# Two-layer mixer with gated attention, pooling, differential attention and latent attention

A Trainium2 kernel in raw Bass, and a series of changes to it. Each change is traced through the code, then its result is given.

Weights stream from HBM in slots of two 128-row chunks by 512 columns, which the sync queue loads into a ring of four `raw` buffers. For each slot the scalar queue writes a rounded part into `wh`, the vector queue writes the remainder into `wl` and raises `split_done`, and the tensor queue forms each product from three matmuls that accumulate in PSUM. The stages in `STAGES` run in order; scalar and vector queues evacuate each group from `ps` and, for most stages, give its banks back through `psum_free[0]` and `psum_free[1]`. Pool computes the inverse roots of the norms, copies operands for the heads and issues a few loads and stores. The kernel places its own semaphore waits and drains, and these order the engines' accesses.

## The inputs

The reference program's inputs, by name, type and shape:

~~~text
x: float32 [1, 256, 2048]
norm_pre_w: float32 [1, 2048]
w_in: float32 [1, 2048, 16400]
mlstm_i_bias: float32 [1, 8]
mlstm_f_bias: float32 [1, 8]
qk_conv_w: float32 [1, 4, 4096]
qk_conv_b: float32 [1, 4096]
mlstm_norm_w: float32 [1, 2048]
pool_w: float32 [1, 4, 256, 256]
pool_scale: float32 [1, 1024]
w_proj_mlstm: float32 [1, 2048, 2048]
w_proj_pool: float32 [1, 1024, 2048]
w_out: float32 [1, 2048, 2048]
norm_post_w: float32 [1, 2048]
meta_tokens_2: float32 [16, 2048]
attn_norm_w_2: float32 [1, 2048]
w_in_2: float32 [1, 2048, 5952]
diff_lambda_2: float32 [1, 4, 64]
diff_subln_w_2: float32 [1, 128]
mla_q_norm_w_2: float32 [1, 512]
w_uq_2: float32 [1, 512, 1536]
mla_kv_norm_w_2: float32 [1, 256]
w_ukv_2: float32 [1, 256, 2048]
w_out_2: float32 [1, 2048, 2048]
final_norm_w_2: float32 [2048]
~~~

## The kernel

This version passes the check below. Parts that the changes do not touch are left out, as marked.

~~~python
import math
import numpy as np
import concourse.bass as bass
from concourse import mybir
F32 = mybir.dt.float32
F32R = mybir.dt.float32r
ACT = mybir.ActivationFunctionType
ALU = mybir.AluOpType
AX = mybir.AxisListType
P = 128
D = 2048
S = 256
META = 16
L2 = S + META
KC = D // P
TOK = S // P
H = 8
HD = D // H
VW = HD + 1
EPS = 1e-6
LAM0 = 0.8 - 0.6 * math.exp(-0.3 * 0)
MLA_SCALE = (128 + 64) ** -0.5
COLS = 512
SLOT_KC = 2
SLOT = SLOT_KC * COLS
RING = 4
LEAD = 3
GROUP = KC // SLOT_KC
STAGES = (
    ("QK", ("qk", "qk"), 4),
    ("V", ("v", "v"), 2),
    ("OZ", ("o", "z"), 4),
    ("UZ", ("u", "zb"), 2),
    ("MG", ("ga", "pa", "gb", "pb"), 4),
    ("WO", ("wo", "wo"), 2),
    ("CKQ", ("cq", "ckv"), 1),
    ("AK", ("ak", "ak"), 1),
    ("AV", ("av", "av"), 1),
    ("AQ", ("aq", "aq"), 1),
    ("UQ", ("uq", "uq", "ur"), 1),
    ("UKV", ("uk", "uk", "uv", "uv"), 1),
    ("G", ("g",), 4),
    ("W2", ("w2", "w2"), 2),
)
N_SLOTS = {"pb": 4, "uq": 2, "ur": 2, "uk": 1, "uv": 1}
def slots_of(kind):
    return N_SLOTS.get(kind, GROUP)
# ... lines 48 to 53 left out
FIRST, SLOTS = first_slots()
GATE_W = 32 + H
OUT_ORDER = (0, 2, 1, 3)
HIGH_AT = (("g", 4, 3, 0), ("g", 5, 3, 0), ("w2", 2, 0, 0), ("w2", 3, 0, 0))
def slot_turn(n, r):
    return n // RING if isinstance(n, int) else (n - r) // RING
def align(n):
    return n + -n % 32
# ... lines 62 to 67 left out
SMALL, SMALL_W = packed((
# ... lines 69 to 71 left out
KEYS = K0 + L2
CONST, CONST_W = packed((
    ("ident", 128), ("ones", 128), ("dmask", 384), ("inv", 64), ("rel", KEYS), ("cmask", KEYS),
    ("slope", 8), ("cos", L2), ("sin", L2), ("rot", 128)))
def build_program(nc, ctx, x, meta, w_stream, w_gates, pool_w, small_in, const_in, post_w, final_w, out):
    x1_dram = nc.dram_tensor("x1_kept", (P, TOK, D), F32, kind="Internal").ap()
    BASE = 16512
    R_X, R_C, R_Y, R_Z, R_V, R_T = 49152, 83968, 116736, 149504, 165888, 182336
    KB4 = 4096
    def sb(name, shape, dt, offset):
        return nc.alloc_sbuf_tensor_at(name, shape, dt, offset=BASE + offset)
# ... lines 83 to 145 left out
    KVP = 3 * P
# ... lines 147 to 162 left out
    ps = nc.alloc_psum_tensor("ps", [P, 8, 512], F32)
    def sm(name, a=0, n=None):
        lo, hi = SMALL[name]
        return small[:, lo + a:lo + a + (n or hi - lo - a)]
    def cn(name, a=0, n=None, p=P):
        lo, hi = CONST[name]
        return const[0:p, lo + a:lo + a + (n or hi - lo - a)]
    ident = cn("ident")
    def spread(ap, n):
        return ap.unsqueeze(2).to_broadcast([ap.shape[0], ap.shape[1], n])
# ... lines 173 to 176 left out
    def sem(name):
        if name not in sems:
            sems[name] = ctx.enter_context(nc.semaphore(name))
        return sems[name]
# ... lines 181 to 185 left out
    def wait(eng, s, v):
        if not isinstance(v, int) or v > 0:
            eng.wait_ge(s, v)
# ... lines 189 to 194 left out
    FIRST_G = group_numbers()
    def pe_group(pe, n, frees, out_at, moving, tiles, tokens, ring=0, kcs=KC, cols=COLS, before=None,
                 chunk=lambda kc: kc):
        hi, lo = moving
        for k in range(kcs // SLOT_KC):
            if before:
                before(k)
            wait(pe, split_done, n + k + 1)
            r = (ring + k) % RING
            def free(c, at):
                if k == 0 and c == 0:
                    for s, v, o in frees:
                        if o == at:
                            wait(pe, s, v)
            for c in range(SLOT_KC):
                kc = k * SLOT_KC + c
                a, z = kc == 0, kc == kcs - 1
                kc = chunk(kc)
                if tiles:
                    for m, t in enumerate(tiles):
                        o = out_at(m)
                        free(c, m)
                        pe.matmul(o, hi[:, kc, t], wh[r][:, c, 0:cols], start=a, stop=False)
                        pe.matmul(o, hi[:, kc, t], wl[r][:, c, 0:cols], start=False, stop=False)
                        last = pe.matmul(o, lo[:, kc, t], wh[r][:, c, 0:cols], start=False, stop=z)
                else:
                    two = tokens.stop - tokens.start <= S
                    for j in range(4):
                        f = slice(j * P, (j + 1) * P)
                        st = a and (j % 2 == 0 or not two)
                        free(c, j)
                        pe.matmul(out_at(j), wh[r][:, c, f], hi[:, kc, tokens], start=st, stop=False,
                                  skip_group_check=True)
                        pe.matmul(out_at(j), wh[r][:, c, f], lo[:, kc, tokens], start=False, stop=False,
                                  skip_group_check=True)
                        last = pe.matmul(out_at(j), wl[r][:, c, f], hi[:, kc, tokens], start=False, stop=z,
                                         skip_group_check=True)
            last.then_inc(slots_done, 1)
    def half_bank(parity):
        return lambda j: ps[:, 2 * parity + j // 2, (j % 2) * S:(j % 2) * S + S]
    def whole_bank(first, width=COLS):
        return lambda m: ps[:, first + m, 0:width]
    def banks(parity):
        return ps[:, 2 * parity:2 * parity + 2, :].rearrange("p b (j s) -> p (b j) s", j=2)
# ... lines 239 to 275 left out
        "sums_d", "squares", "mean", "rstd", "scale", "normed_d", "back_d", "out_d", "turned_m", "kept_m",
        "sums_m", "inverse_m", "normed_m", "back_m", "out_m")}
    s_og, s_oh, s_ol, s_fin, s_x1r, s_yn, s_ysq, s_t4, s_t5, s_t6 = (
        sem("out_gated"), sem("out_high"), sem("out_low"), sem("final_w_in"), sem("x1_back"), sem("y_summed"),
        sem("y_squares"), sem("y_mean"), sem("y_rstd"), sem("y_scaled"))
    s_one, s_pad = sem("vn_ones"), sem("pad_zeroed")
    block = ctx.enter_context(nc.Block())
    @block.sync
    def _(sp):
        for m in range(TOK):
            sp.dma_start(xn[:, m, :], x[m * P:(m + 1) * P, :]).then_inc(s_x[m], 16)
            if m == 0:
                sp.dma_start(small[:, :], small_in).then_inc(s_small, 16)
        sp.dma_start(const[:, :], const_in).then_inc(s_const, 16)
        for n in range(RING):
            sp.dma_start(raw[n][:, :, :], w_stream[n]).then_inc(raw_in[n], 16)
        sp.dma_start(wg[:, :, :], w_gates).then_inc(s_wg, 16)
        with sp.Fori(1, SLOTS // RING) as i:
            for r in range(RING):
                sp.wait_ge(split_done, i * RING + (r - RING + 1))
                sp.dma_start(raw[r][:, :, :], w_stream[bass.ds(i * RING + r, 1), :, :, :].rearrange(
                    "o p c n -> p (o c) n")).then_inc(raw_in[r], 16)
        for n in range(SLOTS - SLOTS % RING, SLOTS):
            sp.wait_ge(split_done, n - RING + 1)
            sp.dma_start(raw[n % RING][:, :, :], w_stream[n]).then_inc(raw_in[n % RING], 16)
        for c in range(4):
            m, q = c // 2, c % 2
            sp.wait_ge(s_t6, c + 1)
            sp.dma_start(out[m * P:(m + 1) * P, q * 1024:(q + 1) * 1024], yn[:, m, q * 1024:(q + 1) * 1024]).then_inc(
                s_out, 16)
        sp.wait_ge(s_xkept, 16)
        sp.wait_ge(s_out, 4 * 16)
    @block.tensor
    def _(pe):
        def turn(o, i, n=P):
            return pe.transpose(o, i, ident[0:n, 0:n])
# ... lines 312 to 319 left out
        by_feature(xn, s_xn, s_xt)
        def groups(name, i, moving, token_kinds=(), before=None):
            kinds = dict((a, b) for a, b, _ in STAGES)[name]
            per = sum(map(slots_of, kinds))
            off = 0
            for j, kind in enumerate(kinds):
                by_token = kind in token_kinds
                pe_group(pe, FIRST[name] + i * per + off,
                         [(psum_free[j % 2], FIRST_G[name] // 2 + i * (len(kinds) // 2) + j // 2, 0)],
                         whole_bank(2 * (j % 2)) if by_token else half_bank(j % 2), moving[kind],
                         [slice(m * P, (m + 1) * P) for m in range(TOK)] if by_token else None, slice(0, S),
                         kcs=slots_of(kind) * SLOT_KC, before=before and (lambda k, j=j, kind=kind: before(j, kind, k)))
                off += slots_of(kind)
        X, Y, Z = (xh, xl), (yh, yl), (zh, zl)
        def x_there(j, kind, k):
            pe.wait_ge(s_xl, (k * SLOT_KC + SLOT_KC - 1) // 4 + 1)
# ... lines 336 to 351 left out
        def head(i, j, k):
            h = i * 2 + j
            if k == 0:
                pe.wait_ge(s_kst, h * 2 + 2)
                pe.wait_ge(s_htc, h + 1)
                pe.matmul(ps[:, 4, 0:S], cn("ones", p=H), mrow[:, :], start=True, stop=True)
                for st in range(TOK):
                    w = S - st * P
                    for dt in range(2):
                        last = pe.matmul(ps[:, 5, st * S:st * S + w], kst[:, dt, st * P:(st + 1) * P],
                                         qk[:, bass.ds(h * 2 + dt, 1), st * P:S].rearrange("p o s -> p (o s)"),
                                         start=dt == 0, stop=dt == 1)
                last.then_inc(s_sc, 1)
            if k == 3:
                pe.wait_ge(s_pt, h + 1)
                for t, st in ((0, 0), (1, 0), (1, 1)):
                    lhs = pt[:, t * P:(t + 1) * P] if st == 0 else pt[:, S:S + P]
                    last = pe.matmul(ps[:, 6 + t, 0:VW], lhs, vn[:, st, bass.ds(h * VW, VW)],
                                     start=st == 0, stop=st == t)
                last.then_inc(s_num, 1)
            if k == 7:
                pe.wait_ge(s_hn, h + 1)
                for dt in range(2):
                    for m in range(TOK):
                        last = turn(ps[:, 4, dt * S + m * P:dt * S + (m + 1) * P], hn[:, m, dt * P:(dt + 1) * P])
                last.then_inc(s_ht, 1)
        pe.wait_ge(s_one, 1)
        with pe.Fori(0, 4) as i:
            groups("OZ", i, {"o": X, "z": X}, before=lambda j, kind, k: head(i, j, k))
        def mix(i, j, k):
            if j == 1 and k == 6:
                pe.wait_ge(s_pool, i + 1)
                pe.wait_ge(s_pw, 16)
                wait(pe, s_zd, i)
                for jj in range(4):
                    for cc in range(2):
                        g = jj // 2
                        last = pe.matmul(ps[:, 4 + g, (jj % 2) * S:(jj % 2) * S + S],
                                         poolw[:, (2 * i + g) * 2 + cc, (jj % 2) * P:(jj % 2) * P + P],
                                         pooled[:, 2 * g + cc, :], start=cc == 0, stop=cc == 1)
                last.then_inc(s_pmm, 1)
        for i in range(2):
            groups("UZ", i, {"u": X, "zb": X}, before=lambda j, kind, k: mix(i, j, k))
        def projected(j, kind, k):
            if kind == "pa" and k == 0:
                pe.wait_ge(s_y, 4)
            if kind == "pb" and k == 0:
                pe.wait_ge(s_zd, 2)
# ... lines 400 to 413 left out
        xtok = [slice(META, META + P), slice(META + P, L2)]
        pe.wait_ge(psum_free[0], uses[0])
        pe.wait_ge(psum_free[1], uses[1])
        pe.wait_ge(s_mtc, 1)
        pe.wait_ge(s_wosq, 4)
        by_feature(xr, s_xs, s_xt2)
        def x2_there(k):
            pe.wait_ge(s_xl2, (k * SLOT_KC + SLOT_KC - 1) // 4 + 1)
        def both():
            return [(psum_free[0], uses[0], 0), (psum_free[1], uses[1], 2)]
        def used(*parities):
            for parity in parities:
                uses[parity] += 1
        n = FIRST["CKQ"]
        pe_group(pe, n, [(psum_free[0], uses[0], 0)], whole_bank(0), X2, xtok, None, before=x2_there)
        used(0)
        pe_group(pe, n + GROUP, [(psum_free[1], uses[1], 0)], whole_bank(2, 384), X2,
                 [slice(0, P), slice(P, 2 * P), slice(L2 - P, L2)], None, cols=384)
        used(1)
        def second(stage, j, k):
            if stage == "AK" and j == 1 and k == 2:
                pe.wait_ge(s_ckn, 1)
                for c in range(3):
                    for t in (0, P, L2 - P):
                        m = min(t // P + (t % P > 0), 2)
                        last = turn(ps[:, 5 + c, t:t + P], ckvn[:, m, c * P:(c + 1) * P])
                last.then_inc(s_ckt, 1)
            if stage == "AV" and j == 0 and k == 2:
                pe.wait_ge(s_krs, 1)
                pe.wait_ge(s_ckl, 1)
                pe.matmul(ps[:, 7, 0:L2], cn("rot"), krs[:, :], start=True, stop=True).then_inc(s_krm, 1)
                pe.wait_ge(s_cqn, 1)
                for c in range(4):
                    for m in range(TOK):
                        last = turn(ps[:, 5 + c // 2, (c % 2) * S + m * P:(c % 2) * S + (m + 1) * P],
                                    cqn[:, m, c * P:(c + 1) * P])
                last.then_inc(s_cqt, 1)
            if stage == "AQ" and k == 3:
                pe.wait_ge(s_avt, j + 1)
                pe.wait_ge(s_cql, 1)
                pe.wait_ge(s_kpe, 1)
                wait(pe, s_avn, j)
                for kt in range(3):
                    w = min(P, L2 - kt * P)
                    for h in range(4):
                        last = turn(ps[0:w, 4 + kt, h * P:(h + 1) * P], avt[:, 4 * j + h, kt * P:kt * P + w])
                last.then_inc(s_avm, 1)
# ... lines 461 to 487 left out
        for j in range(2):
# ... lines 489 to 491 left out
            n += 1
        def scores(p, odd):
            pe.wait_ge(pair["queries"], p * 4 + 4)
            for c in range(2):
# ... lines 496 to 519 left out
        def back(bank, o, s):
            for m in range(TOK):
                last = turn(ps[:, bank, m * P:(m + 1) * P], o[:, m, :])
            last.then_inc(s, 1)
# ... lines 524 to 553 left out
        def gate_group(q):
            pe_group(pe, FIRST["G"] + q * GROUP, [(s_gsum, q, 0)] if not isinstance(q, int) or q else [],
                     half_bank(0), X2, None, slice(META, L2), ring=FIRST["G"] % RING,
                     before=lambda k: quarter(q * 2 + k // 4, k % 4, k // 4))
# ... lines 558 to 564 left out
            def out_there(k):
                if j == 0:
                    if k < 2:
                        quarter(H, k, 0)
                    pe.wait_ge(s_ol, k // 2 + 1)
# ... lines 570 to 608 left out
    def _(act):
        def drain():
            act.drain()
        def split(n, r):
            act.wait_ge(raw_in[r], 16 * slot_turn(n, r) + 16)
            wait(act, slots_done, n - RING + 1)
            act.activation(wh[r][:, :, :], raw[r][:, :, :], ACT.Copy).then_inc(wh_done, 1)
        act.sem_inc(s_htc, 1)
        for m in range(TOK):
            act.wait_ge(s_x[m], 16)
            act.activation(xsq[:, m, :], xn[:, m, :], ACT.Square, accum_out=stat[:, m:m + 1]).then_inc(s_ss, 1)
        for b in range(4):
            if b < LEAD:
                split(b, b)
            act.wait_ge(s_xf, b + 1)
            act.activation(xh[:, 4 * b:4 * b + 4, :], xf[b % 2][:, :, :], ACT.Copy).then_inc(s_xh, 1)
        act.wait_ge(s_wg, 16)
        act.activation(wgh[:, :, :], wg[:, :, :], ACT.Copy).then_inc(s_wgh, 1)
        def evac(kind, k, i, j, done):
            if kind == "qk":
# ... lines 629 to 641 left out
            if kind == "v" and k == 0:
                act.wait_ge(slots_done, done)
                q = i * 2 + j
                for m in range(TOK):
                    last = act.activation(
                        vn[:, m, 2 * q * VW:2 * (q + 1) * VW].rearrange("p (h d) -> p h d", h=2)[:, :, 0:HD],
                        ps[:, 2 * j + m, :].rearrange("p (h d) -> p h d", h=2), ACT.Copy)
                last.then_inc(psum_free[j], 1)
            if kind == "o" and k == 0:
                act.wait_ge(slots_done, done)
                wait(act, s_y, i)
                if isinstance(i, int):
                    act.wait_ge(s_qk, 8)
                act.activation(work[0][:, :, :], banks(0), ACT.Sigmoid).then_inc(psum_free[0], 1)
            if kind == "z" and k == 0:
                act.wait_ge(slots_done, done)
                act.activation(work[1][:, :, :], banks(1), ACT.Sigmoid).then_inc(s_sgz, 1)
            if kind == "u" and k == 0:
                act.wait_ge(slots_done, done)
                wait(act, s_pool, i)
                act.wait_ge(s_pad, 1)
                act.activation(upad[:, :, META:META + S], banks(0), ACT.Copy).then_inc(s_u, 1)
                act.drain().then_inc(psum_free[0], 1)
            if kind == "zb" and k == 0:
                act.wait_ge(slots_done, done)
# ... lines 667 to 669 left out
            if kind == "ga" and k == 0:
# ... lines 671 to 674 left out
                act.activation(work[0][:, :, :], banks(0), ACT.Sigmoid).then_inc(s_ga, 1)
                act.drain().then_inc(psum_free[0], 1)
            if kind == "gb" and k == 0:
                act.wait_ge(slots_done, done)
                act.activation(work[1][:, :, :], banks(0), ACT.Sigmoid).then_inc(s_gb, 1)
                act.drain().then_inc(psum_free[0], 1)
            if kind == "wo" and k == 0:
                act.wait_ge(slots_done, done)
                act.wait_ge(s_m, 4)
                q = i * 2 + j
                for m in range(TOK):
                    last = act.activation(ps[:, 4 + m, :], ps[:, 2 * j + m, :], ACT.Square,
                                          accum_out=stat[:, 12 + 4 * m + q:13 + 4 * m + q])
                    drain()
                act.drain().then_inc(s_wosq, 1)
            if kind == "ckv" and k == 0:
                act.wait_ge(slots_done, done)
                act.activation(ckvn[:, :, :], ps[:, 2:5, 0:384], ACT.Copy)
                act.drain().then_inc(psum_free[1], 1)
                for m in range(3):
                    act.activation(sqs[:, 0:S], ckvn[:, m, 0:S], ACT.Square, accum_out=stat[:, 30 + m:31 + m])
                    drain()
                act.drain().then_inc(s_cks, 1)
            if kind == "cq" and k == 0:
                act.wait_ge(slots_done, done)
                act.activation(cqn[:, :, :], ps[:, 0:2, :], ACT.Copy)
                act.drain().then_inc(psum_free[0], 1)
                for m in range(TOK):
                    act.activation(sqs[:, :], cqn[:, m, :], ACT.Square, accum_out=stat[:, 36 + m:37 + m])
                    drain()
                act.drain().then_inc(s_cqs, 1)
            if kind in ("ak", "av", "uk") and k == 0:
                act.wait_ge(slots_done, done)
                to = {"ak": ak, "av": avt, "uk": kn}[kind]
                for b in range(2):
                    act.activation(to[:, 4 * j + 2 * b:4 * j + 2 * b + 2, :], ps[:, 2 * b:2 * b + 2, 0:L2], ACT.Copy)
                    act.drain().then_inc(psum_free[b], 1)
                if kind == "av":
                    act.sem_inc(s_avt, 1)
            if kind in ("aq", "uq") and k == 0:
                act.wait_ge(slots_done, done)
                to = aq if kind == "aq" else qn
                act.activation(to[:, 4 * j:4 * j + 4, :], banks(j), ACT.Copy).then_inc(psum_free[j], 1)
            if kind == "ur" and k == 0:
                act.wait_ge(slots_done, done)
                act.activation(work[1][:, :, :], banks(0), ACT.Copy)
                act.drain().then_inc(psum_free[0], 1)
                act.sem_inc(s_qpr, 1)
            if kind == "uv" and k == 0:
                act.wait_ge(slots_done, done)
                c = slice((j - 2) * COLS, (j - 1) * COLS)
                act.activation(vbn[:, 0:2, c], ps[:, 0:2, :], ACT.Copy)
                act.drain().then_inc(psum_free[0], 1)
                act.activation(vbn[0:META, 2, c], ps[0:META, 2, :], ACT.Copy)
                act.drain().then_inc(psum_free[1], 1)
            if kind == "g" and k == 2:
                act.wait_ge(s_gsum, i + 1)
# ... lines 732 to 741 left out
        def exps(parts, p, s):
            for x_, bias, total, scale in parts:
                act.activation(x_, x_, ACT.Exp, bias=bias, scale=scale, accum_out=total)
            act.drain().then_inc(s, 1)
        def quarter(p, k, odd):
            first = p if isinstance(p, int) else 2
            here = not isinstance(p, int) or p < H
            b, b1 = 64 + 40 * odd, 64 + 40 * (1 - odd)
            def keep(s, t):
                act.wait_ge(t, p + 1)
                act.activation(wt[:, :], ps[:, 5, 0:384], ACT.Copy)
                act.activation(wts[:, :], ps[0:META, 6, 0:S], ACT.Copy)
                act.drain().then_inc(s, 1)
# ... lines 755 to 790 left out
        def attend(kind, k, i, j):
# ... lines 792 to 803 left out
            for turn, b in enumerate(OUT_ORDER):
                if isinstance(i, int) and (kind, k, i, j) == HIGH_AT[turn]:
                    act.wait_ge(s_og, turn + 1)
                    act.activation(oh[:, 4 * b:4 * b + 4, :], gates[:, 4 * b:4 * b + 4, :], ACT.Copy).then_inc(s_oh, 1)
            if kind == "v" and i == 1 and j == 0 and k == 2:
                act.wait_ge(s_grow, 1)
# ... lines 810 to 818 left out
            if kind in ("o", "z"):
# ... lines 820 to 829 left out
                if k == 7:
                    act.wait_ge(s_ht, h + 1)
                    wait(act, s_y, i)
                    act.activation(work[3][:, 2 * j:2 * j + 2, :],
                                   ps[:, 4, :].rearrange("p (a s) -> p a s", a=2), ACT.Copy).then_inc(s_htc, 1)
        def between():
            for c in range(4):
# ... lines 837 to 840 left out
            for b in range(4):
                act.wait_ge(s_xf2, b + 1)
                act.activation(x2h[:, 4 * b:4 * b + 4, META:L2], x2f[b % 2][:, :, :], ACT.Copy).then_inc(s_xh2, 1)
        run(act, split, evac, attend, {"CKQ": between})
    @block.vector
    def _(dve):
        tt, ts, stt = dve.tensor_tensor, dve.tensor_scalar, dve.scalar_tensor_tensor
        def drain():
            dve.drain()
        def split(n, r):
            dve.wait_ge(wh_done, n + 1)
            tt(wl[r][:, :, :], raw[r][:, :, :], wh[r][:, :, :].bitcast(F32), ALU.subtract).then_inc(split_done, 1)
        dve.wait_ge(s_ss, 1)
        for m in range(TOK):
            dve.wait_ge(s_ss, m + 1)
            ts(stat[:, m:m + 1], stat[:, m:m + 1], 1.0 / D, EPS, ALU.mult, ALU.add).then_inc(s_ms, 1)
        dve.wait_ge(s_const, 16)
        for m in range(TOK):
            dve.wait_ge(s_rstd, m + 1)
            ts(diag[:, m, :], ident, stat[:, 2 + m:3 + m], None, ALU.mult).then_inc(s_xn, 1)
        dve.wait_ge(s_small, 16)
        def x_low(b):
            dve.wait_ge(s_xh, b + 1)
            tt(xl[:, 4 * b:4 * b + 4, :], xf[b % 2][:, :, :], xh[:, 4 * b:4 * b + 4, :].bitcast(F32),
               ALU.subtract).then_inc(s_xl, 1)
        for b in range(4):
            dve.wait_ge(s_xt, b + 1)
            if b >= 2:
                dve.wait_ge(s_xl, b - 1)
            w = sm("norm_pre", 4 * b, 4)
            tt(xf[b % 2][:, :, :], ps[:, 2 * b:2 * b + 2, :].rearrange("p b (j s) -> p (b j) s", j=2), spread(w, S),
               ALU.mult).then_inc(s_xf, 1)
            if b >= 1:
                x_low(b - 1)
            if b < LEAD:
                split(b, b)
        x_low(3)
        dve.wait_ge(s_wgh, 1)
        tt(wgl[:, :, :], wg[:, :, :], wgh[:, :, :].bitcast(F32), ALU.subtract).then_inc(s_wgl, 1)
        def split_high_low(hi, lo, src, s):
            dve.tensor_copy(hi, src)
            drain()
            tt(lo, src, hi.bitcast(F32), ALU.subtract).then_inc(s, 1)
        def evac(kind, k, i, j, done):
            if kind == "qk":
                q = i * 2 + j
                if k < 3:
# ... lines 888 to 894 left out
                    if k == 2:
                        last.then_inc(psum_free[j], 1)
                        dve.drain().then_inc(s_conv, 1)
                    else:
# ... lines 899 to 902 left out
            if kind == "z":
                t = work[2]
                if k == 1:
                    dve.wait_ge(s_sgz, i + 1)
                    tt(t[:, :, :], banks(1), work[1][:, :, :], ALU.mult).then_inc(psum_free[1], 1)
                    drain()
                if k == 2:
# ... lines 910 to 946 left out
            if kind == "zb":
                t = work[2]
                if k == 1:
                    dve.wait_ge(s_zsg, i + 1)
                    tt(t[:, :, :], banks(1), work[1][:, :, :], ALU.mult).then_inc(psum_free[1], 1)
                    drain()
                if k == 2:
# ... lines 954 to 961 left out
            if kind == "pa" and k == 0:
                dve.wait_ge(slots_done, done)
                dve.wait_ge(s_ga, i + 1)
                tt(work[2][:, :, :], banks(1), work[0][:, :, :], ALU.mult).then_inc(psum_free[1], 1)
            if kind == "pb":
                if k == 0:
                    dve.wait_ge(slots_done, done)
                    dve.wait_ge(s_gb, i + 1)
                    tt(work[3][:, :, :], banks(1), work[1][:, :, :], ALU.mult).then_inc(psum_free[1], 1)
                    drain()
                if k == 1:
                    tt(work[2][:, :, :], work[2][:, :, :], work[3][:, :, :], ALU.add)
                    drain()
                if k == 2:
                    split_high_low(mh[:, bass.ds(i * 4, 4), :], ml[:, bass.ds(i * 4, 4), :], work[2][:, :, :], s_m)
                    drain()
            if kind == "wo" and k == 1:
                q = i * 2 + j
                dve.wait_ge(s_wosq, q + 1)
                if q == 3:
                    dve.tensor_reduce(stat[:, 20:22], stat[:, 12:20].rearrange("p (m q) -> p m q", m=2), AX.X, ALU.add)
                    drain()
                    ts(stat[:, 20:22], stat[:, 20:22], 1.0 / D, EPS, ALU.mult, ALU.add).then_inc(s_t1, 1)
                dve.wait_ge(s_post, 16)
                c = slice(q * COLS, (q + 1) * COLS)
                tt(on[:, :, c], ps[:, 2 * j:2 * j + 2, :],
                   postw[:, c].unsqueeze(1).to_broadcast([P, TOK, COLS]), ALU.mult).then_inc(psum_free[j], 1)
            if kind == "ckv":
                if k == 2:
                    dve.wait_ge(s_cks, 1)
                    ts(stat[:, 30:33], stat[:, 30:33], 1.0 / S, EPS, ALU.mult, ALU.add).then_inc(s_ckm, 1)
                if k == 4:
                    dve.wait_ge(s_ckr, 1)
                    for m in range(3):
                        ts(ckvn[:, m, 0:S], ckvn[:, m, 0:S], stat[:, 33 + m:34 + m], None, ALU.mult)
                    dve.drain().then_inc(s_ckn, 1)
            if kind == "cq":
                if k == 2:
                    dve.wait_ge(s_cqs, 1)
                    ts(stat[:, 36:38], stat[:, 36:38], 1.0 / COLS, EPS, ALU.mult, ALU.add).then_inc(s_cqm, 1)
                if k == 4:
                    dve.wait_ge(s_cqr, 1)
# ... lines 1004 to 1020 left out
        def quarter(p, k, odd):
# ... lines 1022 to 1025 left out
            if k == 0:
# ... lines 1027 to 1030 left out
                if here:
                    dve.wait_ge(pair["scores_d"], p + 1)
                    for c in range(2):
                        stt(out=sbd[:, c, :], in0=cn("rel"), scalar=const[:, bass.ds(CONST["slope"][0] + p, 1)],
                            in1=ps[:, 2 + c, 0:KEYS], op0=ALU.mult, op1=ALU.add)
                    drain()
                    for t, (lo, w) in enumerate(segs):
                        dve.tensor_reduce(stat[:, b + 2 * t:b + 2 * t + 2], sbd[:, :, lo:lo + w], AX.X, ALU.max)
                    drain()
                    ts(stat[:, b + 4:b + 8], stat[:, b:b + 4], -0.125, None, ALU.mult).then_inc(pair["max_d"], 1)
            if k == 1:
                if here:
                    dve.wait_ge(pair["exp_d"], p + 1)
                    dve.reciprocal(stat[:, b + 12:b + 16], stat[:, b + 8:b + 12])
                    drain()
                    pairs = stat[:, b + 8:b + 16].rearrange("p (a t c) -> p a t c", a=2, t=2)
                    stt(out=stat[:, b + 16:b + 18], in0=pairs[:, 1, :, 1], scalar=stat[:, 42:43],
                        in1=pairs[:, 0, :, 0], op0=ALU.mult, op1=ALU.mult)
                    drain()
                    for t, (lo, w) in enumerate(segs):
                        stt(out=wmix[:, lo:lo + w], in0=sbd[:, 1, lo:lo + w], scalar=stat[:, b + 16 + t:b + 17 + t],
                            in1=sbd[:, 0, lo:lo + w], op0=ALU.mult, op1=ALU.add)
                    dve.drain().then_inc(pair["mix"], 1)
                if first >= 1:
                    dve.wait_ge(pair["back_m"], p)
                    dve.tensor_copy(oall[:, bass.ds(p + H - 1, 1), :].rearrange("p o s -> p (o s)"),
                                    ps[:, 6, 0:S]).then_inc(pair["out_m"], 1)
                    dve.wait_ge(pair["back_d"], p)
                    ts(oall[:, bass.ds(p - 1, 1), :].rearrange("p o s -> p (o s)"), ps[:, 7, 0:S], sm("subln"), 0.8,
                       ALU.mult, ALU.mult).then_inc(pair["out_d"], 1)
                if here:
                    dve.wait_ge(pair["scores_m"], p + 1)
                    tt(pm[odd][:, :], ps[:, 4, 0:KEYS], cn("cmask"), ALU.add)
                    drain()
                    for t, (lo, w) in enumerate(segs):
                        dve.tensor_reduce(stat[:, b + 26 + t:b + 27 + t], pm[odd][:, lo:lo + w], AX.X, ALU.max)
                    drain()
                    ts(stat[:, b + 28:b + 30], stat[:, b + 26:b + 28], -MLA_SCALE, None, ALU.mult).then_inc(
                        pair["max_m"], 1)
            if k == 2 and here:
                dve.wait_ge(pair["exp_m"], p + 1)
                dve.reciprocal(stat[:, b + 32:b + 34], stat[:, b + 30:b + 32]).then_inc(pair["inverse_m"], 1)
            if k == 3 and here:
                dve.wait_ge(pair["squares"], p + 1)
                ts(stat[:, b + 20:b + 22], stat[:, b + 18:b + 20], 1.0 / P, EPS, ALU.mult, ALU.add).then_inc(
                    pair["mean"], 1)
        def attend(kind, k, i, j):
            if kind == "wo" and j == 0:
                if i == 0 and k == 6:
                    dve.wait_ge(s_mss, 1)
                    ts(stat[0:META, 24:25], stat[0:META, 24:25], 1.0 / D, EPS, ALU.mult, ALU.add).then_inc(s_mms, 1)
                if i == 1 and k == 0:
                    dve.wait_ge(s_mrs, 1)
                    ts(metan[:, :], metan[:, :], stat[0:META, 25:26], None, ALU.mult).then_inc(s_mn, 1)
                if i == 1 and k == 5:
                    dve.wait_ge(s_mt, 1)
                    tt(metat[:, :, :], ps[:, 6, 0:S].rearrange("p (c s) -> p c s", c=KC), spread(sm("attn_norm"), META),
                       ALU.mult).then_inc(s_mtc, 1)
            if kind == "ak" and j == 0 and k == 1:
# ... lines 1090 to 1092 left out
                drain()
                dve.tensor_reduce(stat[:, 40:42], lt, AX.X, ALU.add).then_inc(s_l1, 1)
            if kind == "ak" and j == 0 and k == 7:
                dve.wait_ge(s_l2, 1)
                tt(stat[:, 42:43], stat[:, 41:42], stat[:, 40:41], ALU.subtract)
                drain()
                ts(stat[:, 42:43], stat[:, 42:43], -LAM0, None, ALU.add).then_inc(s_lam, 1)
            if kind == "ak" and j == 1 and k == 5:
                dve.wait_ge(s_ckt, 1)
# ... lines 1102 to 1129 left out
                split_high_low(cqh[:, :, :], cql[:, :, :], work[2][:, :, :], s_cql)
            if kind == "aq" and k == 5:
                dve.wait_ge(s_avm, j + 1)
                if j == 0:
                    dve.wait_ge(s_xkept, 16)
                c = slice(j * COLS, (j + 1) * COLS)
                dve.tensor_copy(avn[:, 0:2, c], ps[:, 4:6, :])
                dve.tensor_copy(avn[0:META, 2, c], ps[0:META, 6, :])
                dve.drain().then_inc(s_avn, 1)
            if kind == "uk" and j == 1 and k == 0:
                dve.wait_ge(s_qpm, 1)
                wide = [P, 4, S]
                tt(work[2][:, :, :], ps[:, 4:6, :].rearrange("p b (j s) -> p (b j) s", j=2),
                   cn("sin", META, S).unsqueeze(1).to_broadcast(wide), ALU.mult)
                tt(qp[:, :, :], work[1][:, :, :], cn("cos", META, S).unsqueeze(1).to_broadcast(wide), ALU.mult)
                drain()
                tt(qp[:, :, :], qp[:, :, :], work[2][:, :, :], ALU.add).then_inc(s_qp, 1)
            if kind == "g":
                quarter(i * 2 + k // 4, k % 4, k // 4)
# ... lines 1149 to 1184 left out
            if kind in ("o", "z"):
# ... lines 1186 to 1207 left out
                if k == 5:
                    dve.wait_ge(s_hsq, h + 1)
                    ts(stat[:, 6:8], stat[:, 4:6], 1.0 / HD, EPS, ALU.mult, ALU.add).then_inc(s_hms, 1)
                if k == 6:
                    dve.wait_ge(s_hrs, h + 1)
# ... lines 1213 to 1217 left out
        def between():
# ... lines 1219 to 1225 left out
            for m in range(TOK):
# ... lines 1227 to 1233 left out
                dve.wait_ge(s_rs2, m + 1)
                ts(diag[:, m, :], ident, stat[:, 28 + m:29 + m], None, ALU.mult).then_inc(s_xs, 1)
            def low(b):
                dve.wait_ge(s_xh2, b + 1)
                tt(x2l[:, 4 * b:4 * b + 4, META:L2], x2f[b % 2][:, :, :],
                   x2h[:, 4 * b:4 * b + 4, META:L2].bitcast(F32), ALU.subtract).then_inc(s_xl2, 1)
# ... lines 1240 to 1251 left out
        drain()
        ts(stat[:, 20:22], stat[:, 20:22], 1.0 / D, EPS, ALU.mult, ALU.add).then_inc(s_t4, 1)
        dve.wait_ge(s_t5, 1)
        dve.wait_ge(s_fin, 16)
# ... lines 1256 to 1260 left out
    def _(pool):
        pool.memset(vn[:, :, :].rearrange("p m (h d) -> p m h d", h=H)[:, :, :, HD:VW], 1.0).then_inc(s_one, 1)
        half = sm("half", 0, 2)
        pool.wait_ge(s_small, 16)
        for m in range(TOK):
            pool.wait_ge(s_ms, m + 1)
            pool.tensor_tensor(stat[:, 2 + m:3 + m], stat[:, m:m + 1], half[:, 0:1], ALU.pow).then_inc(s_rstd, 1)
        def set_down(h):
            e = const[0:H, h:h + 1] if isinstance(h, int) else const[0:H, bass.ds(h, 1)]
            pool.tensor_tensor(mrow[:, :], rows[:, 0, :], e.to_broadcast([H, S]), ALU.mult).then_inc(s_kst, 1)
            pool.tensor_copy(kst[:, :, :], qk[:, bass.ds(h * 2 + KC, 2), :]).then_inc(s_kst, 1)
        def rstd(h):
            pool.wait_ge(s_hms, h + 1)
            pool.tensor_tensor(stat[:, 8:10], stat[:, 6:8], half, ALU.pow).then_inc(s_hrs, 1)
        pool.wait_ge(s_gthr, 1)
        pool.wait_ge(s_qk, 8)
# ... lines 1277 to 1289 left out
        pool.wait_ge(s_mms, 1)
        pool.tensor_tensor(stat[0:META, 25:26], stat[0:META, 24:25], sm("half", 0, 1)[0:META, :], ALU.pow).then_inc(s_mrs, 1)
        pool.wait_ge(s_t1, 1)
        pool.tensor_tensor(stat[:, 22:24], stat[:, 20:22], half, ALU.pow).then_inc(s_t2, 1)
        for m in range(TOK):
            pool.wait_ge(s_ms2, m + 1)
            pool.tensor_tensor(stat[:, 28 + m:29 + m], stat[:, 26 + m:27 + m], half[:, 0:1], ALU.pow).then_inc(s_rs2, 1)
        pool.wait_ge(s_x1, 4)
        pool.dma_start(x1_dram, xr[:, :, :]).then_inc(s_xkept, 16)
        const3 = sm("half", 0, 3)
        pool.wait_ge(s_cqm, 1)
        pool.tensor_tensor(stat[:, 38:40], stat[:, 36:38], half, ALU.pow).then_inc(s_cqr, 1)
        pool.wait_ge(s_ckm, 1)
        pool.tensor_tensor(stat[:, 33:36], stat[:, 30:33], const3, ALU.pow).then_inc(s_ckr, 1)
        def set_queries(p):
            pool.tensor_copy(qst[1][:, :], qn[:, bass.ds(p, 1), :].rearrange("p o s -> p (o s)")).then_inc(
                pair["queries"], 1)
            pool.drain()
            for b in range(2):
                r = slice(64 * b, 64 * b + 64)
                pool.tensor_copy(qhalf[b][r, :], aq[r, bass.ds(p, 1), :].rearrange("p o s -> p (o s)")).then_inc(
                    pair["queries"], 1)
            pool.drain()
        def set_rotated(t):
            pool.tensor_copy(qst[2][:, :], qp[:, bass.ds(t, 1), :].rearrange("p o s -> p (o s)")).then_inc(
                pair["queries"], 1)
        def pair_rstd(p, odd):
            b = 64 + 40 * odd
            pool.wait_ge(pair["mean"], p + 1)
            pool.tensor_tensor(stat[:, b + 22:b + 24], stat[:, b + 20:b + 22], half, ALU.pow).then_inc(pair["rstd"], 1)
        pool.wait_ge(s_qp, 1)
        pool.memset(qhalf[0][64:P, :], 0.0)
# ... lines 1322 to 1325 left out
        with pool.Fori(0, H // 2 - 1) as q:
            pool.wait_ge(pair["scores_m"], q * 2 + 1)
            set_queries(q * 2 + 1)
            set_rotated(q)
            pair_rstd(q * 2, 0)
            pool.wait_ge(pair["scores_m"], q * 2 + 2)
            set_queries(q * 2 + 2)
            set_rotated(q + 1)
            pair_rstd(q * 2 + 1, 1)
        pool.wait_ge(pair["scores_m"], H - 1)
        set_queries(H - 1)
        set_rotated(H // 2 - 1)
        pair_rstd(H - 2, 0)
        pool.wait_ge(pair["scores_m"], H)
        pool.dma_start(finalw[:, :], final_w).then_inc(s_fin, 16)
        pair_rstd(H - 1, 1)
        pool.wait_ge(pair["sums_m"], H)
        pool.dma_start(x1r[:, :, :], x1_dram).then_inc(s_x1r, 16)
        pool.wait_ge(s_t4, 1)
        pool.tensor_tensor(stat[:, 22:24], stat[:, 20:22], half, ALU.pow).then_inc(s_t5, 1)
def small_array(v):
    a = np.zeros((P, SMALL_W), np.float32)
    def put(name, m):
        lo, hi = SMALL[name]
        a[:m.shape[0], lo:hi] = m
# ... lines 1351 to 1362 left out
    put("lambda", np.tile(v["diff_lambda_2"].reshape(1, 256), (P, 1)))
    return a
def gates_array(w):
    a = np.zeros((P, KC, GATE_W), np.float32)
    w = w.reshape(KC, P, 2 * H).transpose(1, 0, 2)
    a[:, :, 0:H], a[:, :, 32:GATE_W] = w[:, :, 0:H], w[:, :, H:]
    return a
def const_array():
    a = np.zeros((P, CONST_W), np.float32)
    def put(name, m):
        lo, hi = CONST[name]
        a[:m.shape[0], lo:hi] = m
# ... lines 1375 to 1381 left out
    put("inv", np.tile(inv, (P, 1)))
# ... lines 1383 to 1388 left out
    put("slope", np.tile(slopes, (P, 1)))
# ... lines 1390 to 1392 left out
    put("cos", np.tile(np.cos(ang), (4, 1)))
    put("sin", np.tile(np.sin(ang), (4, 1)))
# ... lines 1395 to 1401 left out
def stream_array(v):
    def groups(w):
        k, n = w.shape
        return w.reshape(k // (SLOT_KC * P), SLOT_KC, P, n // COLS, COLS).transpose(3, 0, 2, 1, 4)
# ... lines 1406 to 1418 left out
    uk, uv = groups(ukv[:, :, 0].reshape(256, 1024)), groups(ukv[:, :, 1].reshape(256, 1024))
    w2o = groups(v["w_out_2"].reshape(4, D // 4, D)[list(OUT_ORDER)].reshape(D, D))
    order = [*q, *k, *vv]
    for i in range(4):
        order += [o[i], z[i]]
    for i in range(2):
        order += [u[i], zb[i]]
    for i in range(4):
        order += [ga[i], pa[i], gb[i], pb[i]]
    order += [*wo, *cq, *ckv, *ak, *av, *aq, *uqn, *uqr, *uk, *uv, *ag, *bg, *w2o]
    return np.concatenate(order)
def kernel(**v):
    from contextlib import ExitStack
    import concourse.bacc as bacc
    from concourse.bass_utils import run_bass_kernel_spmd
    v = {name: np.asarray(a) for name, a in v.items()}
    w_in = v["w_in"].reshape(D, -1)
    arrays = {
        "x": v["x"].reshape(S, D),
        "meta": v["meta_tokens_2"],
        "w_stream": stream_array(v),
        "w_gates": gates_array(w_in[:, 5 * D:5 * D + 2 * H]),
        "pool_w": np.ascontiguousarray(v["pool_w"].reshape(4, 2, P, HD).transpose(2, 0, 1, 3).reshape(P, 8, HD)),
        "small": small_array(v),
        "const": const_array(),
        "post_w": np.tile(v["norm_post_w"].reshape(1, D), (P, 1)),
        "final_w": np.tile(v["final_norm_w_2"].reshape(1, D), (P, 1)),
    }
    nc = bacc.Bacc("TRN2", target_bir_lowering=False, num_devices=1)
    args = [nc.dram_tensor(f"in_{name}", a.shape, mybir.dt.from_np(a.dtype), kind="ExternalInput").ap()
            for name, a in arrays.items()]
    out = nc.dram_tensor("out", (S, D), F32, kind="ExternalOutput").ap()
    with ExitStack() as ctx:
        build_program(nc, ctx, *args, out)
    r = run_bass_kernel_spmd(nc, [{f"in_{name}": a for name, a in arrays.items()}], core_ids=[0])
    return r.results[0]["out"].reshape(1, S, D)
~~~

## The check

Each version is built for the chip and then run in the instruction-level simulator with its race detector on. The run must end, and the outputs must be finite and agree with the reference within bounds. A version can fail by a data race (a PSUM bank conflict among them), a semaphore race, a deadlock, NaN or inf, wrong values, a read of memory that it has not written, or a refusal by the build. The simulator fills memory that was never written with NaN and refuses most reads of bytes that still belong to an earlier tile.

## Change 1, to the kernel above

~~~diff
--- before.py
+++ after.py
@@ -282,14 +282,13 @@
     block = ctx.enter_context(nc.Block())
     @block.sync
     def _(sp):
-        for m in range(TOK):
-            sp.dma_start(xn[:, m, :], x[m * P:(m + 1) * P, :]).then_inc(s_x[m], 16)
-            if m == 0:
-                sp.dma_start(small[:, :], small_in).then_inc(s_small, 16)
-        sp.dma_start(const[:, :], const_in).then_inc(s_const, 16)
+        sp.dma_start(xn[:, 0, :], x[0:P, :]).then_inc(s_x[0], 16)
+        sp.dma_start(small[:, :], small_in).then_inc(s_small, 16)
+        sp.dma_start(xn[:, 1, :], x[P:S, :]).then_inc(s_x[1], 16)
         for n in range(RING):
             sp.dma_start(raw[n][:, :, :], w_stream[n]).then_inc(raw_in[n], 16)
         sp.dma_start(wg[:, :, :], w_gates).then_inc(s_wg, 16)
+        sp.dma_start(const[:, :], const_in).then_inc(s_const, 16)
         with sp.Fori(1, SLOTS // RING) as i:
             for r in range(RING):
                 sp.wait_ge(split_done, i * RING + (r - RING + 1))
@@ -376,6 +375,7 @@
                         last = turn(ps[:, 4, dt * S + m * P:dt * S + (m + 1) * P], hn[:, m, dt * P:(dt + 1) * P])
                 last.then_inc(s_ht, 1)
         pe.wait_ge(s_one, 1)
+        pe.wait_ge(s_const, 16)
         with pe.Fori(0, 4) as i:
             groups("OZ", i, {"o": X, "z": X}, before=lambda j, kind, k: head(i, j, k))
         def mix(i, j, k):
~~~

The change unrolls the two `xn` loads, issues the `const` load after the `raw` and `wg` loads, and adds a wait on `s_const` in the tensor queue before the OZ loop. Two things are to be checked: whether every read of `const` is ordered after `s_const`, and whether the sync queue reaches the `const` load without a wait that depends on it.

The vector queue holds `dve.wait_ge(s_const, 16)` ahead of its two `diag` writes, which read `ident` and raise `s_xn`. The call `by_feature(xn, s_xn, s_xt)` is handed that semaphore, and no increment of it precedes the wait. Every vector `split` also stands behind the wait, so `split_done` is 0 until `const` has landed, and each `pe_group` matmul needs at least 1. The printed tensor reads in `head`, `cn("ones", p=H)` and `ident` through `turn`, follow the new `pe.wait_ge(s_const, 16)`. Pool reads `const` in `set_down`, behind `pool.wait_ge(s_qk, 8)`, and no QK matmul runs before `const` has landed. One load raises `s_const`, and the Trainium skill's page "DMA: Bandwidth & Descriptors" states that the full 16 means all data landed.

Ahead of the `const` load the sync queue issues eight loads: two of `xn`, `small`, four of `raw`, and `wg`. No `wait_ge` stands among them. The first wait, on `split_done` for 1 at i = 1 and r = 0, comes after `const` is issued, so no circle forms. With TOK = 2, `x[0:P, :]` and `x[P:S, :]` are the loop's own slices, each with its own semaphore.

Verdict: it passes the check.

Result: the version passed the check.

## Change 2, to the kernel above

~~~diff
--- before.py
+++ after.py
@@ -33,7 +33,7 @@
     ("UZ", ("u", "zb"), 2),
     ("MG", ("ga", "pa", "gb", "pb"), 4),
     ("WO", ("wo", "wo"), 2),
-    ("CKQ", ("cq", "ckv"), 1),
+    ("CKQ", ("ckv", "cq"), 1),
     ("AK", ("ak", "ak"), 1),
     ("AV", ("av", "av"), 1),
     ("AQ", ("aq", "aq"), 1),
@@ -425,10 +425,10 @@
             for parity in parities:
                 uses[parity] += 1
         n = FIRST["CKQ"]
-        pe_group(pe, n, [(psum_free[0], uses[0], 0)], whole_bank(0), X2, xtok, None, before=x2_there)
+        pe_group(pe, n, [(psum_free[0], uses[0], 0)], lambda m: ps[:, (0, 1, 4)[m], 0:384], X2,
+                 [slice(0, P), slice(P, 2 * P), slice(L2 - P, L2)], None, cols=384, before=x2_there)
         used(0)
-        pe_group(pe, n + GROUP, [(psum_free[1], uses[1], 0)], whole_bank(2, 384), X2,
-                 [slice(0, P), slice(P, 2 * P), slice(L2 - P, L2)], None, cols=384)
+        pe_group(pe, n + GROUP, [(psum_free[1], uses[1], 0)], whole_bank(2), X2, xtok, None)
         used(1)
         def second(stage, j, k):
             if stage == "AK" and j == 1 and k == 2:
@@ -689,16 +689,17 @@
                 act.drain().then_inc(s_wosq, 1)
             if kind == "ckv" and k == 0:
                 act.wait_ge(slots_done, done)
-                act.activation(ckvn[:, :, :], ps[:, 2:5, 0:384], ACT.Copy)
-                act.drain().then_inc(psum_free[1], 1)
+                act.activation(ckvn[:, 0:2, :], ps[:, 0:2, 0:384], ACT.Copy)
+                act.activation(ckvn[:, 2, :], ps[:, 4, 0:384], ACT.Copy)
+                act.drain().then_inc(psum_free[0], 1)
                 for m in range(3):
                     act.activation(sqs[:, 0:S], ckvn[:, m, 0:S], ACT.Square, accum_out=stat[:, 30 + m:31 + m])
                     drain()
                 act.drain().then_inc(s_cks, 1)
             if kind == "cq" and k == 0:
                 act.wait_ge(slots_done, done)
-                act.activation(cqn[:, :, :], ps[:, 0:2, :], ACT.Copy)
-                act.drain().then_inc(psum_free[0], 1)
+                act.activation(cqn[:, :, :], ps[:, 2:4, :], ACT.Copy)
+                act.drain().then_inc(psum_free[1], 1)
                 for m in range(TOK):
                     act.activation(sqs[:, :], cqn[:, m, :], ACT.Square, accum_out=stat[:, 36 + m:37 + m])
                     drain()
@@ -1297,10 +1298,10 @@
         pool.wait_ge(s_x1, 4)
         pool.dma_start(x1_dram, xr[:, :, :]).then_inc(s_xkept, 16)
         const3 = sm("half", 0, 3)
+        pool.wait_ge(s_ckm, 1)
+        pool.tensor_tensor(stat[:, 33:36], stat[:, 30:33], const3, ALU.pow).then_inc(s_ckr, 1)
         pool.wait_ge(s_cqm, 1)
         pool.tensor_tensor(stat[:, 38:40], stat[:, 36:38], half, ALU.pow).then_inc(s_cqr, 1)
-        pool.wait_ge(s_ckm, 1)
-        pool.tensor_tensor(stat[:, 33:36], stat[:, 30:33], const3, ALU.pow).then_inc(s_ckr, 1)
         def set_queries(p):
             pool.tensor_copy(qst[1][:, :], qn[:, bass.ds(p, 1), :].rearrange("p o s -> p (o s)")).then_inc(
                 pair["queries"], 1)
@@ -1425,7 +1426,7 @@
         order += [u[i], zb[i]]
     for i in range(4):
         order += [ga[i], pa[i], gb[i], pb[i]]
-    order += [*wo, *cq, *ckv, *ak, *av, *aq, *uqn, *uqr, *uk, *uv, *ag, *bg, *w2o]
+    order += [*wo, *ckv, *cq, *ak, *av, *aq, *uqn, *uqr, *uk, *uv, *ag, *bg, *w2o]
     return np.concatenate(order)
 def kernel(**v):
     from contextlib import ExitStack
~~~

The change runs `ckv` before `cq` throughout, with `ckv` in banks 0, 1 and 4 of `ps` and `cq` in banks 2 and 3. Two things are to be checked: whether Pool's waits on `s_ckm` and `s_cqm` follow the order in which they are raised, and whether all earlier accesses to bank 4 have finished when the first `ckv` matmul writes it.

The stage tuple, the weight stream and both `pe_group` calls put `ckv` in slots n to n + 7 and `cq` in the next eight. Vector raises `s_ckm` at `ckv` step 2 and waits on `s_ckr` at step 4. Pool serves `s_ckm` first, so `s_ckr` needs nothing of `cq`; this place holds.

The transposed `xr` takes 16 × 256 = 4096 fp32 per partition, all eight banks. The printed first norm takes block b of `by_feature` from `ps[:, 2 * b:2 * b + 2, :]`, so block 2 leaves from banks 4 and 5. It goes to `x2f[0]`, which `low(0)` reads until it raises `s_xl2` to 1.

At k = 0 `x2_there` waits for (0 + 1) // 4 + 1 = 1, that same increment. `psum_free[0]` was met before `by_feature`, slot n was split LEAD = 3 slots ahead, and output m = 2 has no entry in `frees`. Its matmul writes bank 4 while vector reads block 2, with no order. The page "PSUM — Partial Sum Buffer" of the Trainium skill says the hardware does not arbitrate such accesses.

Verdict: it fails with a data race.

Result: the version failed with a data race.

~~~text
PsumBankConflict: PSUM bank conflict (core 0): PE WRITE(ps) and the earlier DVE READ(ps) both use PSUM bank 4, partitions 0-31, and nothing orders them: the earlier instruction is DVE instruction #660 and engine PE is only synchronized with DVE instructions through #659. Two engines may not access one 2048-byte PSUM bank within the same 32-partition quadrant at the same time, reads included and whether or not their bytes overlap (here partitions 0-127 on DVE and 0-127 on PE): the bank is one single-ported RAM per partition and the hardware does not arbitrate. On trn2 the NEFF runs to completion and NRT reports TRAINIUM_NC_ERROR_TYPE_PSUM_COLLISION (NRT_EXEC_COMPLETED_WITH_ERR, code 1004), a colliding read can return corrupted data and a colliding Activation or DVE write is mostly dropped; measured for every pairing of a PE write, an Activation read or write and a DVE read or write in one block, clean across quadrants and across banks. Order the two with a semaphore wait, or put them on different banks. (neuron-cc's scheduler fences such pairs, in a pass concourse does not run; Tile serializes the accesses to each PSUM bank.)
[cut]
~~~

## Change 3, to the kernel above

~~~diff
--- before.py
+++ after.py
@@ -872,8 +872,6 @@
                ALU.mult).then_inc(s_xf, 1)
             if b >= 1:
                 x_low(b - 1)
-            if b < LEAD:
-                split(b, b)
         x_low(3)
         dve.wait_ge(s_wgh, 1)
         tt(wgl[:, :, :], wg[:, :, :], wgh[:, :, :].bitcast(F32), ALU.subtract).then_inc(s_wgl, 1)
@@ -978,10 +976,6 @@
             if kind == "wo" and k == 1:
                 q = i * 2 + j
                 dve.wait_ge(s_wosq, q + 1)
-                if q == 3:
-                    dve.tensor_reduce(stat[:, 20:22], stat[:, 12:20].rearrange("p (m q) -> p m q", m=2), AX.X, ALU.add)
-                    drain()
-                    ts(stat[:, 20:22], stat[:, 20:22], 1.0 / D, EPS, ALU.mult, ALU.add).then_inc(s_t1, 1)
                 dve.wait_ge(s_post, 16)
                 c = slice(q * COLS, (q + 1) * COLS)
                 tt(on[:, :, c], ps[:, 2 * j:2 * j + 2, :],
@@ -1038,6 +1032,14 @@
                         dve.tensor_reduce(stat[:, b + 2 * t:b + 2 * t + 2], sbd[:, :, lo:lo + w], AX.X, ALU.max)
                     drain()
                     ts(stat[:, b + 4:b + 8], stat[:, b:b + 4], -0.125, None, ALU.mult).then_inc(pair["max_d"], 1)
+                    dve.wait_ge(pair["scores_m"], p + 1)
+                    tt(pm[odd][:, :], ps[:, 4, 0:KEYS], cn("cmask"), ALU.add)
+                    drain()
+                    for t, (lo, w) in enumerate(segs):
+                        dve.tensor_reduce(stat[:, b + 26 + t:b + 27 + t], pm[odd][:, lo:lo + w], AX.X, ALU.max)
+                    drain()
+                    ts(stat[:, b + 28:b + 30], stat[:, b + 26:b + 28], -MLA_SCALE, None, ALU.mult).then_inc(
+                        pair["max_m"], 1)
             if k == 1:
                 if here:
                     dve.wait_ge(pair["exp_d"], p + 1)
@@ -1058,15 +1060,6 @@
                     dve.wait_ge(pair["back_d"], p)
                     ts(oall[:, bass.ds(p - 1, 1), :].rearrange("p o s -> p (o s)"), ps[:, 7, 0:S], sm("subln"), 0.8,
                        ALU.mult, ALU.mult).then_inc(pair["out_d"], 1)
-                if here:
-                    dve.wait_ge(pair["scores_m"], p + 1)
-                    tt(pm[odd][:, :], ps[:, 4, 0:KEYS], cn("cmask"), ALU.add)
-                    drain()
-                    for t, (lo, w) in enumerate(segs):
-                        dve.tensor_reduce(stat[:, b + 26 + t:b + 27 + t], pm[odd][:, lo:lo + w], AX.X, ALU.max)
-                    drain()
-                    ts(stat[:, b + 28:b + 30], stat[:, b + 26:b + 28], -MLA_SCALE, None, ALU.mult).then_inc(
-                        pair["max_m"], 1)
             if k == 2 and here:
                 dve.wait_ge(pair["exp_m"], p + 1)
                 dve.reciprocal(stat[:, b + 32:b + 34], stat[:, b + 30:b + 32]).then_inc(pair["inverse_m"], 1)
@@ -1136,7 +1129,7 @@
                 dve.tensor_copy(avn[:, 0:2, c], ps[:, 4:6, :])
                 dve.tensor_copy(avn[0:META, 2, c], ps[0:META, 6, :])
                 dve.drain().then_inc(s_avn, 1)
-            if kind == "uk" and j == 1 and k == 0:
+            if kind == "uv" and j == 2 and k == 0:
                 dve.wait_ge(s_qpm, 1)
                 wide = [P, 4, S]
                 tt(work[2][:, :, :], ps[:, 4:6, :].rearrange("p b (j s) -> p (b j) s", j=2),
~~~

The change removes the vector queue's early `split` calls and its `s_t1` block, moves the `scores_m` work in `quarter` to step 0, and computes `qp` at `uv`. Two things are to be checked: whether `split_done` is still raised for the first `LEAD` slots before their matmuls wait on it, and whether `s_t1` is still raised for Pool's wait before the `s_t2` increment.

`split_done` is raised only by the vector `split`, once per slot, and the tensor queue waits for a count: `wait(pe, split_done, n + k + 1)`, which is 1 for slot 0. The scalar loop keeps `split(b, b)` for b = 0, 1, 2, so `wh[0]` to `wh[2]` are written and `wh_done` reaches 3. The removed vector calls were the ones that write `wl[0]` to `wl[2]` for those slots. The `split` handed to `run` carries on at slot 3, where it waits for `wh_done` of 4 and writes `wl[3]`.

That call makes the first increment, so the tensor queue's wait for slot 0 passes on it. The first QK group then reads `wl[r]` with r = 0, which nothing has written. On a chip, old bytes would enter the sums.

`s_t1` had its only printed increment in the removed block. Pool therefore stays at `pool.wait_ge(s_t1, 1)` and `s_t2` is never raised, a second fault. It belongs to WO, the sixth stage, while `wl[0]` is read in QK, the first.

Verdict: it reads memory that it has not written, or goes out of bounds.

Result: the version read memory that it had not written, or went out of bounds.

~~~text
RuntimeError: Attempt to read data for sbuf tensor wl0_57 (id: 14) accessed memory that's uninitialized
~~~

## Change 4, to the kernel above

~~~diff
--- before.py
+++ after.py
@@ -33,7 +33,7 @@
     ("UZ", ("u", "zb"), 2),
     ("MG", ("ga", "pa", "gb", "pb"), 4),
     ("WO", ("wo", "wo"), 2),
-    ("CKQ", ("cq", "ckv"), 1),
+    ("CKQ", ("ckv", "cq"), 1),
     ("AK", ("ak", "ak"), 1),
     ("AV", ("av", "av"), 1),
     ("AQ", ("aq", "aq"), 1),
@@ -689,16 +689,17 @@
                 act.drain().then_inc(s_wosq, 1)
             if kind == "ckv" and k == 0:
                 act.wait_ge(slots_done, done)
-                act.activation(ckvn[:, :, :], ps[:, 2:5, 0:384], ACT.Copy)
-                act.drain().then_inc(psum_free[1], 1)
+                act.activation(ckvn[:, 0:2, :], ps[:, 0:2, 0:384], ACT.Copy)
+                act.activation(ckvn[:, 2, :], ps[:, 4, 0:384], ACT.Copy)
+                act.drain().then_inc(psum_free[0], 1)
                 for m in range(3):
                     act.activation(sqs[:, 0:S], ckvn[:, m, 0:S], ACT.Square, accum_out=stat[:, 30 + m:31 + m])
                     drain()
                 act.drain().then_inc(s_cks, 1)
             if kind == "cq" and k == 0:
                 act.wait_ge(slots_done, done)
-                act.activation(cqn[:, :, :], ps[:, 0:2, :], ACT.Copy)
-                act.drain().then_inc(psum_free[0], 1)
+                act.activation(cqn[:, :, :], ps[:, 2:4, :], ACT.Copy)
+                act.drain().then_inc(psum_free[1], 1)
                 for m in range(TOK):
                     act.activation(sqs[:, :], cqn[:, m, :], ACT.Square, accum_out=stat[:, 36 + m:37 + m])
                     drain()
@@ -1297,10 +1298,10 @@
         pool.wait_ge(s_x1, 4)
         pool.dma_start(x1_dram, xr[:, :, :]).then_inc(s_xkept, 16)
         const3 = sm("half", 0, 3)
+        pool.wait_ge(s_ckm, 1)
+        pool.tensor_tensor(stat[:, 33:36], stat[:, 30:33], const3, ALU.pow).then_inc(s_ckr, 1)
         pool.wait_ge(s_cqm, 1)
         pool.tensor_tensor(stat[:, 38:40], stat[:, 36:38], half, ALU.pow).then_inc(s_cqr, 1)
-        pool.wait_ge(s_ckm, 1)
-        pool.tensor_tensor(stat[:, 33:36], stat[:, 30:33], const3, ALU.pow).then_inc(s_ckr, 1)
         def set_queries(p):
             pool.tensor_copy(qst[1][:, :], qn[:, bass.ds(p, 1), :].rearrange("p o s -> p (o s)")).then_inc(
                 pair["queries"], 1)
@@ -1425,7 +1426,7 @@
         order += [u[i], zb[i]]
     for i in range(4):
         order += [ga[i], pa[i], gb[i], pb[i]]
-    order += [*wo, *cq, *ckv, *ak, *av, *aq, *uqn, *uqr, *uk, *uv, *ag, *bg, *w2o]
+    order += [*wo, *ckv, *cq, *ak, *av, *aq, *uqn, *uqr, *uk, *uv, *ag, *bg, *w2o]
     return np.concatenate(order)
 def kernel(**v):
     from contextlib import ExitStack
~~~

The change swaps `cq` and `ckv` in `STAGES`, the weight stream, the scalar evacuations and Pool's waits, and leaves the two CKQ `pe_group` calls as printed. Two things are to be checked: whether each `pe_group` call covers the columns and token tiles of the weights it now receives, and whether the `ckv` copy reads `ps[:, 4, 0:384]` after the matmuls that write it.

The first CKQ call uses `whole_bank(0)`, `xtok` and 512 columns, and now receives the `ckv` weights. It writes tokens 16 to 271 into banks 0 and 1. `ckvn` is turned later as three tiles at tokens 0, 128 and 144, so its first two tiles hold the wrong tokens. The second call, now with `cq`, covers three tiles from token 0 and only 384 columns, while `cqn` takes all 512. These wrong values show only in the output.

The `ckv` copy reads `ps[:, 4, 0:384]` after `act.wait_ge(slots_done, done)`, which covers the eight slots of the first call. None of them writes bank 4. Its writer is output m = 2 of the second call, `whole_bank(2, 384)`, already in that call's first chunk.

That call waits for `psum_free[1]` at `uses[1]`, met before `by_feature`, and for `split_done` of a slot split LEAD = 3 slots ahead. Neither depends on the copy. The tensor queue goes on into bank 4 while the scalar queue reads it, and nothing orders the two. This race comes before any output is compared.

Verdict: it fails with a data race.

Result: the version failed with a data race.

~~~text
PsumBankConflict: PSUM bank conflict (core 0): Activation READ(ps) and the earlier PE WRITE(ps) both use PSUM bank 4, partitions 0-31, and nothing orders them: the earlier instruction is PE instruction #7643 and engine Activation is only synchronized with PE instructions through #7636. Two engines may not access one 2048-byte PSUM bank within the same 32-partition quadrant at the same time, reads included and whether or not their bytes overlap (here partitions 0-127 on PE and 0-127 on Activation): the bank is one single-ported RAM per partition and the hardware does not arbitrate. On trn2 the NEFF runs to completion and NRT reports TRAINIUM_NC_ERROR_TYPE_PSUM_COLLISION (NRT_EXEC_COMPLETED_WITH_ERR, code 1004), a colliding read can return corrupted data and a colliding Activation or DVE write is mostly dropped; measured for every pairing of a PE write, an Activation read or write and a DVE read or write in one block, clean across quadrants and across banks. Order the two with a semaphore wait, or put them on different banks. (neuron-cc's scheduler fences such pairs, in a pass concourse does not run; Tile serializes the accesses to each PSUM bank.)
[cut]
~~~

## Change 5, to the kernel above

~~~diff
--- before.py
+++ after.py
@@ -689,8 +689,9 @@
                 act.drain().then_inc(s_wosq, 1)
             if kind == "ckv" and k == 0:
                 act.wait_ge(slots_done, done)
-                act.activation(ckvn[:, :, :], ps[:, 2:5, 0:384], ACT.Copy)
-                act.drain().then_inc(psum_free[1], 1)
+                act.activation(ckvn[:, 0:2, :], ps[:, 0:2, 0:384], ACT.Copy)
+                act.activation(ckvn[:, 2, :], ps[:, 4, 0:384], ACT.Copy)
+                act.drain().then_inc(psum_free[0], 1)
                 for m in range(3):
                     act.activation(sqs[:, 0:S], ckvn[:, m, 0:S], ACT.Square, accum_out=stat[:, 30 + m:31 + m])
                     drain()
~~~

The change makes the `ckv` evacuation copy banks 0, 1 and 4 of `ps` into `ckvn` and raise `psum_free[0]` in place of `psum_free[1]`. Two things are to be checked: whether the banks copied are those the `ckv` `pe_group` writes, and whether `psum_free[0]` and `psum_free[1]` each reach the counts in `uses` only once their banks are free.

The `ckv` group is the second CKQ call, `whole_bank(2, 384)` with three tiles: banks 2, 3 and 4. Banks 0 and 1 come from `whole_bank(0)` and hold `cq`, whose copy into `cqn` ends with `act.drain().then_inc(psum_free[0], 1)`. The new copy reads `ps[:, 0:2, 0:384]`, so two of its three banks are not those of `ckv`, and they have already been given back.

After `used(0)` the next writer of bank 0 needs one more `psum_free[0]`, and the `cq` copy supplies it. That writer is AK, whose evacuation covers `ps[:, 2 * b:2 * b + 2, 0:L2]`, banks 0 to 3. The `ckv` copy waits only for the last `ckv` slot, and from that slot the tensor queue goes on to AK's output 0. It writes bank 0 while scalar reads it, with no order between them.

`psum_free[1]` is a second fault. `used(1)` counts a release that the `ckv` copy no longer gives, and `both()` holds output 2 for it. AK's evacuation would raise it, but waits for slots that need output 2. Output 0 precedes that wait, so the race is met first.

Verdict: it fails with a data race.

Result: the version failed with a data race.

~~~text
PsumBankConflict: PSUM bank conflict (core 0): Activation READ(ps) and the earlier PE WRITE(ps) both use PSUM bank 0, partitions 0-31, and nothing orders them: the earlier instruction is PE instruction #7783 and engine Activation is only synchronized with PE instructions through #7780. Two engines may not access one 2048-byte PSUM bank within the same 32-partition quadrant at the same time, reads included and whether or not their bytes overlap (here partitions 0-127 on PE and 0-127 on Activation): the bank is one single-ported RAM per partition and the hardware does not arbitrate. On trn2 the NEFF runs to completion and NRT reports TRAINIUM_NC_ERROR_TYPE_PSUM_COLLISION (NRT_EXEC_COMPLETED_WITH_ERR, code 1004), a colliding read can return corrupted data and a colliding Activation or DVE write is mostly dropped; measured for every pairing of a PE write, an Activation read or write and a DVE read or write in one block, clean across quadrants and across banks. Order the two with a semaphore wait, or put them on different banks. (neuron-cc's scheduler fences such pairs, in a pass concourse does not run; Tile serializes the accesses to each PSUM bank.)
[cut]
~~~
